# A change to a kernel

A Trainium2 kernel in Tile. Each change is traced through the code before it is run; then its result is given, and at the end why.

## The inputs

From the reference program:

~~~python
D_MODEL = 2048
BATCH = 1
SEQ = 256
DEPTH = 1
CHUNK = 64
MIX_W = D_MODEL // 2
N_BRANCH = 3
LRU_W = MIX_W
LRU_BLOCKS = 16
LRU_BW = LRU_W // LRU_BLOCKS
CONV_W = 4
LRU_C = 8.0
ATT_HEADS = 8
ATT_HD = MIX_W // ATT_HEADS
ATT_LEFT_CHUNKS = 8
ATT_BAND = (ATT_LEFT_CHUNKS + 1) * CHUNK
MAX_REL = 128
N_REL = 2 * MAX_REL + 1
SSM_W = MIX_W
SSM_GROUP = 16
SSM_G = SSM_W // SSM_GROUP
SSM_P = 64
FFN_HIDDEN = -(-8 * D_MODEL // (3 * 256)) * 256
IN_SPLITS = [LRU_W, LRU_W, MIX_W, MIX_W, MIX_W, SSM_W]
IN_W = sum(IN_SPLITS) + N_BRANCH * D_MODEL
NORM_EPS = 1e-6
MASK_VALUE = -1e30
kernel_name = "hybrid_gated_lru_chunkattn_s5_encoder"
~~~

The reference program's inputs, by name, type and shape:

~~~text
x: float32 [1, 256, 2048]
norm_mix_g: float32 [1, 2048]
w_in: float32 [1, 2048, 12288]
gate_bias: float32 [1, 3, 2048]
lru_conv_w: float32 [1, 4, 1024]
lru_conv_b: float32 [1, 1024]
lru_wa: float32 [1, 16, 64, 64]
lru_ba: float32 [1, 1024]
lru_wx: float32 [1, 16, 64, 64]
lru_bx: float32 [1, 1024]
lru_lambda: float32 [1, 1024]
attn_rel_bias: float32 [1, 8, 257]
ssm_a_re: float32 [1, 64, 64]
ssm_a_im: float32 [1, 64, 64]
ssm_b_re: float32 [1, 64, 64, 16]
ssm_b_im: float32 [1, 64, 64, 16]
ssm_c_re: float32 [1, 64, 16, 64]
ssm_c_im: float32 [1, 64, 16, 64]
ssm_d: float32 [1, 1024]
ssm_log_step: float32 [1, 64]
ssm_w_glu: float32 [1, 1024, 2048]
w_branch: float32 [1, 3, 1024, 2048]
w_out: float32 [1, 2048, 2048]
norm_ffn_g: float32 [1, 2048]
w_ffn_gate: float32 [1, 2048, 5632]
w_ffn_up: float32 [1, 2048, 5632]
w_ffn_down: float32 [1, 5632, 2048]
norm_final_g: float32 [2048]
~~~

## The kernel

This version passes the check below. Parts that the changes do not touch are left out, as marked.

~~~python
import math
from contextlib import ExitStack
import numpy as np
import concourse.bass as bass
import concourse.tile as tile
from concourse import mybir
from concourse._compat import with_exitstack
F32 = mybir.dt.float32
F32R = mybir.dt.float32r
BF16 = mybir.dt.bfloat16
I32 = mybir.dt.int32
AF = mybir.ActivationFunctionType
ALU = mybir.AluOpType
AX = mybir.AxisListType
P = 128
S = 256
D = 2048
KT = D // P
MW = 1024
HID = 5632
NH = 8
EPS = 1e-6
MASK = -1e30
UK = 2
RAWB = 4
LEAD = 5
PARTB = 3
AHEAD = 2
WARM = 9
# ... lines 30 to 35 stand in the diff
W_AP = 0.2
W_MIN = 0.15
MAGIC = 12582912.0
LOG2E = 1.4426950408889634
LN2_HI = 0.693359375
LN2_LO = -2.12194440e-4
TWO_PI = 2.0 * math.pi
PI_C1 = 6.28125
PI_C2 = float(np.array([np.float32(TWO_PI - PI_C1).view(np.uint32) & np.uint32(0xFFFFF000)], np.uint32).view(np.float32)[0])
PI_C3 = float(TWO_PI - PI_C1 - PI_C2)
SIN_S = 6.283185005187988
RB_EXT = 384
C_ID = 0
C_IOTA = 128
C_BM = 384
C_CM = 386
C_HPI = 390
C_TINY = 391
C_N = 392
R_G1, R_G2, R_CW, R_CB, R_BA, R_BX, R_LAM, R_D, R_S5 = 0, 16, 32, 64, 72, 80, 88, 96, 104
R_N = 200
class Meter:
    def __init__(self, eng, load, key, weigh):
        self._eng, self._load, self._key, self._weigh = eng, load, key, weigh
    def __getattr__(self, name):
        fn = getattr(self._eng, name)
        def call(*args, **kw):
            self._load[self._key] += self._weigh(name, args, kw)
            return fn(*args, **kw)
        return call
# ... lines 66 to 76 left out
def _weigh_act():
    tables = {AF.Exp: {0}, AF.Tanh: {0, 11}, AF.Gelu_apprx_tanh: {11}, AF.Sin: {9}, AF.Sqrt: {3}}
    now = [3]
    def weigh(name, args, kw):
# ... lines 81 to 83 left out
        if name == "activation":
# ... lines 85 to 88 left out
            if "accum_out" in kw:
# ... lines 90 to 100 left out
):
    nc = tc.nc
    ctx.enter_context(tc.manual_schedule())
    state = {"done": 0}
    load = {"vec": 0.0, "act": 0.0, "pe": 0.0}
    vec = Meter(nc.vector, load, "vec", _weigh_vec)
# ... lines 107 to 110 left out
    w_gate, w_up, w_down = w_ffn_gate[0], w_ffn_up[0], w_ffn_down[0]
    const = ctx.enter_context(tc.tile_pool(name="const", bufs=1))
    wp = ctx.enter_context(tc.tile_pool(name="wp", bufs=3))
    big = ctx.enter_context(tc.tile_pool(name="big", bufs=1))
    tp = ctx.enter_context(tc.tile_pool(name="tp", bufs=2))
    pm = ctx.enter_context(tc.tile_pool(name="pm", bufs=4, space=bass.MemoryType.PSUM))
    ps = ctx.enter_context(tc.tile_pool(name="ps", bufs=2, space=bass.MemoryType.PSUM))
    taken = {"sm": -9}
    def sm(name):
        taken["sm"] = state["done"]
        return ps.tile([P, 512], F32, tag="sm", name=name, bufs=2)
    def sm_free():
        while state["done"] < taken["sm"] + 1:
            yield None
    xa = big.tile([P, 2, D], F32, tag="A", name="xa")
    xf = big.tile([P, KT, S], F32, tag="B", name="xf")
    cst = const.tile([P, C_N], F32, name="cst")
    prm = const.tile([P, R_N], F32, name="prm")
    warm = tp.tile([P, 512], BF16, tag="t", name="warm")
# ... lines 130 to 133 left out
    for _ in range(WARM):
# ... lines 135 to 137 left out
    g1 = prm[:, R_G1:R_G1 + KT]
    def split(dst_hi, dst_lo, src, scale=None):
        if scale is None:
            act.copy(dst_hi, src)
            vec.tensor_sub(dst_lo, src, dst_hi.bitcast(F32))
        else:
            act.activation(dst_hi, src, AF.Identity, scale=scale)
            vec.scalar_tensor_tensor(dst_lo, src, scale, dst_hi.bitcast(F32), ALU.mult, ALU.subtract)
    def rstd_of(dst, ss, scr):
        v, t = scr[:, 0:2], scr[:, 2:4]
        vec.tensor_scalar(v, ss, 1.0 / D, EPS, ALU.mult, ALU.add)
# ... lines 149 to 154 left out
    def expacc(dst, src, tmp):
        xc, kf, r = (tmp[:, i] for i in range(3))
        ki = tmp[:, 3].bitcast(I32)
        vec.tensor_scalar(xc, src, -104.0, 89.0, ALU.max, ALU.min)
# ... lines 159 to 171 left out
    steps = []
    raws, his, los = {}, {}, {}
    on_load, on_step, place = {}, {}, {}
    paired = {}
    late, late_pe = {}, {}
    def later(n, fn):
        late.setdefault(state["done"] + n, []).append(fn)
    def later_pe(n, fn):
        late_pe.setdefault(state["done"] + n, []).append(fn)
    def add_job(src, kt, c0, body, pre=None):
        for k0 in range(0, kt, UK):
            steps.append((src, k0, c0, body, kt, pre if k0 == 0 else None))
    def load_unit(i):
        if i >= len(steps):
# ... lines 186 to 188 left out
        if i in paired:
            return
        src, k0, c0 = steps[i][:3]
        raw = wp.tile([P, UK, 512], F32, tag="raw", name="raw", bufs=RAWB)
        raws[i] = raw
        if i > 1:
            nc.sync.dma_start(
                raw, src[k0 * P:(k0 + UK) * P, c0:c0 + 512].rearrange("(k p) n -> p k n", p=P))
        else:
            for kk in range(UK):
                if i == 0:
                    nc.sync.dma_start(xf[:, kk, :], x_fm[:, kk, :])
                nc.sync.dma_start(raw[:, kk, :], src[(k0 + kk) * P:(k0 + kk + 1) * P, c0:c0 + 512])
    def hi_part(i, kk=slice(None)):
        if i >= len(steps):
            return
        if i not in his:
            if i in place:
                his[i], los[i] = place[i]()
            else:
                his[i] = wp.tile([P, UK, 512], F32R, tag="hi", name="hi", bufs=PARTB)
                los[i] = wp.tile([P, UK, 512], F32R, tag="lo", name="lo", bufs=PARTB)
        if i in paired:
            paired[i].high(i)
        else:
            act.copy(his[i][:, kk, :], raws[i][:, kk, :])
    def lo_part(i, kk=slice(None)):
        if i in paired:
            paired[i].low(i)
        elif i < len(steps):
            vec.tensor_sub(los[i][:, kk, :], raws[i][:, kk, :], his[i][:, kk, :].bitcast(F32))
    def as_body(get_x, evac):
        acc = {}
        def body(i, k0, kt):
            xh, xl = get_x()
            if k0 == 0:
                for h in range(2):
                    acc[h] = pm.tile([P, 512], F32, tag="mm", name="mm")
            hi, lo = his.pop(i), los.pop(i)
            raws.pop(i)
            for kk in range(UK):
                k = k0 + kk
                for h in range(2):
                    hs = slice(h * P, (h + 1) * P)
                    pe.matmul(acc[h], xh[:, k, hs], hi[:, kk, :], start=k == 0, stop=False)
                    pe.matmul(acc[h], xl[:, k, hs], hi[:, kk, :], start=False, stop=False)
                    pe.matmul(acc[h], xh[:, k, hs], lo[:, kk, :], start=False, stop=k == kt - 1)
            if k0 + UK == kt:
                evac(dict(acc))
        return body
    xth = big.tile([P, KT, S], F32R, tag="TH", name="xth")
    xtl = big.tile([P, KT, S], F32R, tag="TL", name="xtl")
    def transpose_tokens(src, kt0, name):
        t = sm(name)
        for i in range(2):
            for h in range(2):
                pe.transpose(t[:, i * S + h * P:i * S + (h + 1) * P], src(h, kt0 + i), ident)
        return t
# ... lines 247 to 252 left out
    def prep_x(c):
        for k in (2 * c, 2 * c + 1):
            split(xth[:, k, :], xtl[:, k, :], xf[:, k, :], g1[:, k:k + 1])
    mix = ctx.enter_context(ExitStack())
    mx = mix.enter_context(tc.tile_pool(name="mx", bufs=1))
# ... lines 258 to 261 left out
    def x_square(i):
        h, q = divmod(i, 2)
        junk = mx.tile([P, MW], F32, tag="bd", name="junk")
        act.activation(junk, xa[:, h, q * MW:(q + 1) * MW], AF.Square, accum_out=ssx[:, h, q:q + 1])
        if i == 3:
            vec.tensor_reduce(ss, ssx, AX.X, ALU.add)
# ... lines 268 to 271 left out
    ready = set()
    def proj_job(off, evac, pre=None):
        def when_normed(acc):
            later(max(1, NORM_STEP + 1 - state["done"]), lambda: evac(acc))
        add_job(w_in, KT, off, as_body(lambda: (xth, xtl), when_normed), pre)
    def fm_evac(name, dst):
        def evac(acc):
            t = tp.tile([P, 2, 512], F32, tag="t", name="tm")
            for h in range(2):
                act.activation(t[:, h, :], acc[h], AF.Identity, scale=rstd[:, h:h + 1])
            def turn():
                for m in (0, 2):
                    tt = transpose_tokens(lambda h, k: t[:, h, k * P:(k + 1) * P], m, "fm_ps")
                    later(1, lambda m=m, tt=tt: act.copy(dst(m), tt.rearrange("p (k s) -> p k s", k=2)))
                later(2, lambda: ready.add(name))
            later_pe(1, turn)
# ... lines 288 to 291 left out
    def lru_dst(hf, i):
        def dst(m):
            if (hf, i) not in lru:
                lru[hf, i] = mx.tile([P, 4, S + 3], F32, tag="m4", name=("xp", "gt")[i], bufs=5)
# ... lines 296 to 305 left out
    def gate_jobs(br):
        def bias():
            if br == 0:
                merged[0] = big.tile([P, 2, D], F32, tag="B", name="merged")
# ... lines 310 to 313 left out
        def pre():
            later_pe(3, bias)
        for n in range(4):
            cs = slice(n * 512, (n + 1) * 512)
# ... lines 318 to 326 left out
    def branch_jobs(br, need):
        for n in range(4):
            cs = slice(n * 512, (n + 1) * 512)
            pre = (lambda: drain(need)) if n == 0 else None
            get = lambda: yt[br]
            tg = {}
            if br == 2:
                def evac_glu(acc, tg=tg):
                    def do():
                        t = tp.tile([P, 2, 512], F32, tag="t", name="tg")
                        for h in range(2):
                            act.activation(t[:, h, :], acc[h], AF.Tanh, scale=0.5)
                        tg[0] = t
                    later(1, do)
                add_job(w_glu, NH, n * 512, as_body(get, evac_glu), pre)
                pre = None
            def evac(acc, n=n, cs=cs, tg=tg):
                def do():
                    g, m = gb[br], merged[0]
                    for h in range(2):
                        if br == 0:
                            vec.scalar_tensor_tensor(m[:, h, cs], m[:, h, cs], 1.0, acc[h], ALU.add, ALU.mult)
                        elif br == 1:
                            vec.scalar_tensor_tensor(g[:, h, cs], g[:, h, cs], 1.0, acc[h], ALU.add, ALU.mult)
                            vec.tensor_add(m[:, h, cs], m[:, h, cs], g[:, h, cs])
                        else:
                            t = tg[0]
                            vec.scalar_tensor_tensor(t[:, h, :], t[:, h, :], 1.0, acc[h], ALU.add, ALU.mult)
                            vec.scalar_tensor_tensor(t[:, h, :], g[:, h, cs], 1.0, t[:, h, :], ALU.add, ALU.mult)
                            vec.scalar_tensor_tensor(m[:, h, cs], t[:, h, :], 0.5, m[:, h, cs], ALU.mult, ALU.add)
                    if br == 1 and n == 3:
                        ready.add("br1")
                    if br == 2:
                        later_pe(1, lambda: merged_transposes(n))
# ... lines 361 to 367 left out
        for k0 in (4 * n, 4 * n + 2):
# ... lines 369 to 383 left out
        def evac_v(acc, hf=hf):
# ... lines 385 to 393 left out
    def gen_lru():
# ... lines 395 to 398 left out
        yield from expacc(e, ab, const.tile([P, 4, 8], F32, name="ea"))
# ... lines 400 to 417 left out
        for hf in range(2):
# ... lines 419 to 426 left out
            for m in range(4):
                j = 4 * hf + m
                act.activation(xc[:, m, :], xp[:, m, 0:S], AF.Identity, bias=prm[:, R_CB + j:R_CB + j + 1],
                               scale=prm[:, R_CW + j:R_CW + j + 1])
            yield 1
            for m in range(4):
                j = 4 * hf + m
                def col(r):
# ... lines 435 to 493 left out
    def gen_att():
# ... lines 495 to 504 left out
        first = True
        for hf in range(2):
# ... lines 507 to 514 left out
            if first:
                yt[1] = tuple(mx.tile([P, NH, S], F32R, tag=f"y{i}", name=f"yb{i}") for i in range(2))
                first = False
            q, k, v = (qkv[n, hf] for n in "qkv")
            for pr in range(2):
# ... lines 520 to 543 left out
                for i in range(2):
                    for w, cs in ((0, slice(0, P)), (1, slice(P, 384))):
                        act.activation(s[:, i, cs], s[:, i, cs], AF.Exp, bias=st[:, 0, w, i:i + 1],
                                       accum_out=st[:, 1, w, i:i + 1])
# ... lines 548 to 563 left out
                for i in range(2):
                    pt = mx.tile([P, 384], F32, tag="pt", name="pt", bufs=2)
                    act.copy(pt, tpss[i][:, :384])
                    pts.append(pt)
# ... lines 568 to 570 left out
                for i in range(2):
# ... lines 572 to 574 left out
                    vs = slice(m * P, (m + 1) * P)
# ... lines 576 to 578 left out
                    ops.append(op)
                yield 1
                for i in range(2):
                    h = 4 * hf + 2 * pr + i
                    split(yt[1][0][:, h, :], yt[1][1][:, h, :], ops[i][:, :S])
# ... lines 584 to 587 left out
    def to_scratch(dst, b0, src):
        st = mx.tile([P, 2, 2, S], F32R, tag="T2", name="stage")
        act.copy(st[:, 0], src)
        yield 0
        vec.tensor_sub(st[:, 1], src, st[:, 0].bitcast(F32))
# ... lines 593 to 596 left out
    def load_bc(b):
        bc = mx.tile([P, 2, 4, S], F32R, tag="bc", name="bc")
        for i, src, order in ((0, sbc, (0, 0, 1)), (1, sbu, (0, 1, 0))):
            for k, part in enumerate(order):
                pool.dma_start(bc[32 * k:32 * k + 32, i], src[part, b].rearrange("(j p) s -> p j s", p=32))
        return bc
    def gen_s5():
# ... lines 604 to 611 left out
        tmp = mx.tile([P, 4, 32], F32, tag="T1", name="eb", bufs=2)
# ... lines 613 to 627 left out
        act.activation(w0, f, AF.Sin, scale=SIN_S)
        act.activation(w1, w1, AF.Sin, bias=hpi, scale=-SIN_S)
# ... lines 630 to 678 left out
        for b in range(NH):
            ct = mx.tile([P, 2, 4, 2, 16], F32, tag="ct", name="ct")
            for g in range(2):
                act.activation(ct[:, :, :, g, :], co[:, :, 4 * b:4 * b + 4, :], AF.Identity,
                               scale=cst[:, C_BM + g:C_BM + g + 1])
            ctv = ct.rearrange("p i j g c -> p i (j g c)")
            ys = []
            for sb in range(2):
# ... lines 687 to 689 left out
                pt = s5["bu"].pop(s)
                cs_, sn, mg = s5["tabs"].pop(s)
                fl = lambda t: t.rearrange("p a b -> p (a b)")
                csb, snb = (fl(t).unsqueeze(1).to_broadcast([P, 2, 512]) for t in (cs_, sn))
                t1 = mx.tile([P, 2, 512], F32, tag="T1", name="t1", bufs=2)
# ... lines 695 to 713 left out
                ys.append(t1)
# ... lines 715 to 717 left out
            for part in range(2):
                for jj in range(4):
                    rs = slice(32 * jj, 32 * jj + 32)
                    pe.matmul(yp[rs, :S], ctv[:, part, rs], ys[jj // 2][:, part, (jj % 2) * S:(jj % 2 + 1) * S],
                              start=part == 0, stop=part == 1)
# ... lines 723 to 726 left out
    def gen_tab():
# ... lines 728 to 730 left out
        for s in range(16):
            while s5["tab"] < s - 1:
                yield None
            cs_ = mx.tile([P, 2, S], F32, tag="cs", name="cs", bufs=2)
            q = mx.tile([P, 2, S], F32, tag="sn", name="sn", bufs=2)
            mg = mx.tile([P, 2, S], F32, tag="mg", name="mg", bufs=2)
            for i in range(2):
                act.activation(mg[:, i, :], iota, AF.Identity, scale=0.0, bias=s5["mag"][:, 2 * s + i:2 * s + i + 1])
                act.activation(q[:, i, :], iota, AF.Identity, scale=s5["f"][:, 2 * s + i:2 * s + i + 1])
# ... lines 740 to 745 left out
            act.activation(q, q, AF.Sin, scale=-SIN_S)
            act.activation(cs_, cs_, AF.Sin, bias=hpi, scale=-SIN_S)
            s5["tabs"][s] = (cs_, q, mg)
            yield 1
    def gen_bu():
        bc = s5["load"]
        for s in range(16):
# ... lines 753 to 757 left out
            pt = ps.tile([P, 2, 512], F32, tag="bu", name="bu", bufs=1)
# ... lines 759 to 771 left out
    def gen_yc():
# ... lines 773 to 775 left out
        yt[2] = tuple(mx.tile([P, NH, S], F32R, tag=f"y{i}", name=f"yc{i}") for i in range(2))
        for b in range(0, NH, 2):
# ... lines 778 to 781 left out
            act.copy(yt[2][0][:, b:b + 2], u[:, b:b + 2])
# ... lines 783 to 787 left out
    held = {}
    def bg_turn(end):
        while load["vec"] + LO_WEIGHT < end + ROOM and load["act"] < end + ROOM_ACT:
            for name in ORDER:
                if name not in bgs or held.get(name, 0) > state["done"]:
# ... lines 793 to 796 left out
                elif h is None or h > 0:
                    held[name] = state["done"] + (h or 1)
                if h is not None:
                    break
            else:
                return
    def drain(name):
        names = {"lru": ("lru",), "att": ("att",), "s5": ("s5", "tab", "bu", "yc")}[name]
        while any(n in bgs for n in names):
            taken["sm"] = -9
            for n in ORDER:
                if n in names and n in bgs and next(bgs[n], "end") == "end":
                    del bgs[n]
    for c in range(8):
        on_load[c] = lambda c=c: load_x(c)
    for i in range(4):
        on_load[8 + i] = lambda i=i: load_xa(i)
        on_step[NORM_STEP - 3 + i] = lambda i=i: x_square(i)
    def load_params():
        nc.sync.dma_start(cst, consts)
        nc.sync.dma_start(prm[:, R_G2:], params[:, R_G2:])
    on_load[12] = load_params
    fx = {}
    ss4 = const.tile([P, 2, 4], F32, name="ss4")
    rstd2 = const.tile([P, 2], F32, name="rstd2")
    def after_mix():
        mix.close()
        fp = ctx.enter_context(tc.tile_pool(name="fp", bufs=1))
        fx["fp"] = fp
        fx["h2"] = tuple(fp.tile([P, KT, S], F32R, tag=t, name=t) for t in ("h2h", "h2l"))
        def residual():
            fx["x2"] = big.tile([P, 2, D], F32, tag="A", name="x2")
            act.dma_start(fx["x2"], x.rearrange("(h p) d -> p h d", p=P))
        later_pe(2, residual)
# ... lines 831 to 837 stand in the diff
        sf = w[:, 1, :].rearrange("p (i s) -> p i s", i=4)
        for i in range(2):
            act.activation(a[:, i], t[:, i * S:(i + 1) * S], AF.Identity, scale=prm[:, R_G2 + k0 + i:R_G2 + k0 + i + 1])
        a11, a21, a12, a22 = a[:, 0, :P], a[:, 0, P:], a[:, 1, :P], a[:, 1, P:]
        def sums():
            act.copy(h2h[:, k0:k0 + 2, :], a)
            vec.tensor_add(sf[:, 0], a21, a22)
            vec.tensor_sub(sf[:, 1], sf[:, 0], a11)
            vec.tensor_sub(sf[:, 2], a11, a21)
            vec.tensor_sub(sf[:, 3], a12, sf[:, 1])
            def low():
                act.copy(fx["sum"][:, k0 // 2, 0], sf)
                vec.tensor_sub(h2l[:, k0:k0 + 2, :], a, h2h[:, k0:k0 + 2, :].bitcast(F32))
                vec.tensor_sub(fx["sum"][:, k0 // 2, 1], sf, fx["sum"][:, k0 // 2, 0].bitcast(F32))
            later(1, low)
        later(1, sums)
    for n in range(4):
        cs = slice(n * 512, (n + 1) * 512)
        def evac_out(acc, n=n, cs=cs):
            def add():
                x2 = fx["x2"]
                for h in range(2):
                    vec.scalar_tensor_tensor(x2[:, h, cs], acc[h], 0.5, x2[:, h, cs], ALU.mult, ALU.add)
                later(1, square)
                later_pe(1, turn)
            def square():
                sq = tp.tile([P, 2, 512], F32, tag="t", name="sq")
                for h in range(2):
                    act.activation(sq[:, h, :], fx["x2"][:, h, cs], AF.Square, accum_out=ss4[:, h, n:n + 1])
                if n == 3:
                    def norm():
                        vec.tensor_reduce(ss, ss4, AX.X, ALU.add)
                        rstd_of(rstd2, ss, scr)
                    later(1, norm)
            def turn():
                for k0 in (4 * n, 4 * n + 2):
                    t = transpose_tokens(lambda h, k: fx["x2"][:, h, k * P:(k + 1) * P], k0, "h2_ps")
                    def parts(k0=k0, t=t):
                        h2h, h2l = fx["h2"]
                        if k0 < 2 * NQ:
                            left_sums(k0, t)
                            return
                        for i in range(2):
                            split(h2h[:, k0 + i, :], h2l[:, k0 + i, :], t[:, i * S:(i + 1) * S],
                                  prm[:, R_G2 + k0 + i:R_G2 + k0 + i + 1])
                    later(1, parts)
            later(1, add)
        add_job(w_out, KT, n * 512, as_body(lambda: mt[0], evac_out), after_mix if n == 0 else None)
    sq3 = const.tile([P, 2, 4], F32, name="sq3")
    at = {}
    parts = ((0, 6), (6, 11))
# ... lines 889 to 924 stand in the diff
                fx["mixed"] = big.tile([P, 2, 2, 2, 512], F32R, tag="TH", name="pmix")
            if not hasattr(self, "raw"):
                self.first = i
# ... lines 928 to 936 stand in the diff
                vec.tensor_sub(self.t[0], self.raw[:, 1:3], self.raw[:, 0:2])
        def high(self, i):
            mixed, raw = fx["mixed"], self.raw
            if i == self.first:
                act.copy(mixed[:, 0, 0], self.t[0])
                act.copy(his[i][:, 0, :], raw[:, 0])
            else:
                act.copy(mixed[:, 1, 0], self.t[1])
                act.copy(his[i], raw[:, 2:4])
        def low(self, i):
            mixed, raw = fx["mixed"], self.raw
            if i == self.first:
                t = tp.tile([P, 2, 512], F32, tag="t", name="mix")
                self.t.append(t)
                vec.tensor_sub(t[:, 0], raw[:, 2], self.t[0][:, 0])
                vec.tensor_sub(t[:, 1], raw[:, 3], t[:, 0])
                vec.tensor_sub(mixed[:, 0, 1], self.t[0], mixed[:, 0, 0].bitcast(F32))
                vec.tensor_sub(los[i][:, 0, :], raw[:, 0], his[i][:, 0, :].bitcast(F32))
            else:
# ... lines 956 to 1026 stand in the diff
            for k0 in k0s:
                tt = transpose_tokens(lambda h, k: b["sg"][:, h, k * P:(k + 1) * P], k0, "at_ps")
# ... lines 1029 to 1103 stand in the diff
    n_res = 8 // UK
    base = len(steps)
    def resident(i):
        q = i // n_res
        if i % n_res == 0:
            pool_, tags = ((big, ("TH", "TL")), (fx["fp"], ("h2h", "h2l")))[q]
            kept.append(tuple(pool_.tile([P, 8, 512], F32R, tag=t, name="res") for t in tags))
        return tuple(t[:, (i % n_res) * UK:(i % n_res + 1) * UK, :] for t in kept[q])
    for i in range(2 * n_res):
        place[base + i] = lambda i=i: resident(i)
    units = []
    cs3 = slice(1536, 2048)
    def finish(h, acc):
        x2 = fx["x2"]
        xv = x2[:, h, cs3]
        sq = tp.tile([P, 2, 512], F32, tag="t", name="sq")
        v, t, w, v2 = (scr3[:, h, i:i + 1] for i in range(4))
        fin = tp.tile([P, 512], F32, tag="t", name="fin")
        for q, vq in ((0, v), (1, v2)):
            qs = slice(q * S, (q + 1) * S)
            vec.tensor_add(xv[:, qs], xv[:, qs], acc[:, qs])
            act.activation(sq[:, 0, qs], xv[:, qs], AF.Square, accum_out=vq)
        vec.tensor_scalar(t, v, 1.0 / D, sq3[:, h, 3:4], ALU.mult, ALU.add)
        vec.tensor_mul(fin[:, :S], xv[:, :S], fx["gf"][:, 0, 1536:1536 + S])
        vec.scalar_tensor_tensor(v, v2, 1.0 / D, t, ALU.mult, ALU.add)
        act.activation(t, v, AF.Sqrt)
        vec.tensor_mul(fin[:, S:], xv[:, S:], fx["gf"][:, 0, 1536 + S:2048])
        r = rstd3[:, h:h + 1]
        vec.reciprocal(r, t)
        vec.scalar_tensor_tensor(w, r, v, r, ALU.mult, ALU.mult)
# ... lines 1134 to 1136 left out
        for on_act, xs, c0 in ((False, x2[:, h, :512], 0), (True, x2[:, h, 1024:1536], 1024),
                               (False, x2[:, h, 512:1024], 512), (True, fin, 1536)):
            if on_act:
                act.activation(xs, xs, AF.Identity, scale=r)
            else:
                vec.tensor_scalar(xs, xs, r, None, ALU.mult)
            nc.sync.dma_start(o[:, c0:c0 + 512], xs)
    def last_body(i, k0, kt):
        ah, al = at[1]
        n0 = len(units)
        units.extend((his[i][:, kk, :], los[i][:, kk, :]) for kk in range(UK))
        todo = [(0, k) for k in range(n0, len(units))]
        if len(units) == kt:
            todo += [(1, k) for k in range(kt)]
        for h, k in todo:
            if k == 0:
                last_acc[h] = pm.tile([P, 512], F32, tag="mm", name="mm")
            hi, lo = units[k]
            hs = slice(h * P, (h + 1) * P)
            pe.matmul(last_acc[h], ah[:, k, hs], hi, start=k == 0, stop=False)
            pe.matmul(last_acc[h], al[:, k, hs], hi, start=False, stop=False)
            pe.matmul(last_acc[h], ah[:, k, hs], lo, start=False, stop=k == kt - 1)
            if k == kt - 1:
                finish(h, last_acc[h])
    last_acc = {}
    add_job(src, kt, 1536, last_body, lambda: act.activation(wsc, cst[:, C_HPI:C_HPI + 1], AF.Sqrt))
# ... lines 1163 to 1166 left out
    for i in range(AHEAD):
        for kk in range(UK):
            k = UK * i + kk
            split(xth[:, k, :], xtl[:, k, :], xf[:, k, :], g1[:, k:k + 1])
            hi_part(i, kk)
            lo_part(i, kk)
    for d in range(len(steps)):
        state["done"] = d
        src, k0, c0, body, kt, pre = steps[d]
# ... lines 1176 to 1178 left out
        if d + LEAD + 1 in paired:
            paired[d + LEAD + 1].load(d + LEAD + 1)
# ... lines 1181 to 1183 left out
        if pre is not None:
            pre()
        if d in on_step:
            on_step[d]()
        for fn in late.pop(d, ()):
            fn()
        body(d, k0, kt)
        for fn in late_pe.pop(d, ()):
            fn()
# ... lines 1193 to 1195 left out
        if d + AHEAD + 1 in paired:
            paired[d + AHEAD + 1].mix(d + AHEAD + 1)
_INS = ["x", "w_in", "gate_bias", "attn_rel_bias", "ssm_w_glu", "w_branch", "w_out",
        "w_ffn_gate", "w_ffn_up", "w_ffn_down", "norm_final_g"]
def _laid_out(inp):
    cols = lambda a: np.asarray(a).reshape(-1, P).T
    step = np.repeat(np.asarray(inp["ssm_log_step"])[0].reshape(32, 2), 64, axis=1)
    params = np.concatenate([cols(a) for a in (
# ... lines 1204 to 1206 left out
    for i, w in enumerate((inp["lru_wa"], inp["lru_wx"])):
# ... lines 1208 to 1219 left out
    x_fm = np.asarray(inp["x"])[0].T.reshape(KT, P, S).transpose(1, 0, 2)
# ... lines 1221 to 1234 left out
def kernel(**inputs):
# ... lines 1236 to 1241 left out
    for name in _INS + list(extra):
        a = np.ascontiguousarray(extra[name] if name in extra else inputs[name])
        arrays[f"in_{name}"] = a
        args.append(nc.dram_tensor(f"in_{name}", a.shape, mybir.dt.from_np(a.dtype), kind="ExternalInput").ap())
    args.append(nc.dram_tensor("out_0", (1, S, D), F32, kind="ExternalOutput").ap())
# ... lines 1247 to 1250 left out
~~~

## The check

Each version is built for the chip and then run in the instruction-level simulator with its race detector on. The run must end, and the outputs must be finite and agree with the reference within bounds. A version can fail by a data race, a semaphore race, a deadlock, NaN or inf, wrong values, a read of memory that it has not written, or a refusal by the build. The simulator fills memory that was never written with NaN and refuses most reads of bytes that still belong to an earlier tile. Tile gives a tile its slot at its first write; tiles of one tag take their slots in the order in which the code first writes them, while other ready work may be reordered; a deadlock over slots is found when the kernel is built.

## Change 1, to the kernel above

~~~diff
--- before.py
+++ after.py
@@ -30,6 +30,9 @@
 NORM_STEP = 13
 NQ = 3
 FFN_ORDER = 'p0 p0 g p1 p1 u p2 p2 u g g g g u u u'
+FIRST_ORDER = 'g g g u u u p0 p0 g p1 p1 g g u u u'
+DOWN_ORDER = ('g g g g u u u u p0 p0 g p1 p1 u p2 p2 g g g g u u u u',
+              'g g g g u u u p0 p0 g p1 p1 u g g g u u u u')
 ROOM = 0.4
 LO_WEIGHT = 1.22
 ROOM_ACT = 1.5
@@ -831,7 +834,7 @@
     def left_sums(k0, t):
         h2h, h2l = fx["h2"]
         if k0 == 0:
-            fx["sum"] = big.tile([P, NQ, 2, 4, P], F32R, tag="B", name="lsum")
+            fx["sum"] = big.tile([P, NQ + 1, 2, 4, P], F32R, tag="B", name="lsum")
             fx["acc"] = fx["fp"].tile([P, 2, 512], F32, name="acc")
         w = tp.tile([P, 2, 512], F32, tag="t", name="lw")
         a = w[:, 0, :].rearrange("p (k s) -> p k s", k=2)
@@ -889,36 +892,9 @@
     def load_gain():
         fx["gf"] = big.tile([P, 2, D], F32, tag="B", name="gf")
         act.dma_start(fx["gf"][:, 0, :], norm_final_g.partition_broadcast(P))
-    def ffn_up(part, n, n0):
-        sg = {}
-        def evac_gate(acc):
-            def do():
-                t = fx["fp"].tile([P, 2, 512], F32, tag="sg", name="sg", bufs=2)
-                for h in range(2):
-                    act.activation(t[:, h, :], acc[h], AF.Silu, scale=rstd2[:, h:h + 1])
-                sg[0] = t
-            later(1, do)
-        def evac_up(acc):
-            kb = 4 * (n - n0)
-            def do():
-                if n == n0:
-                    at[part] = tuple(fx["fp"].tile([P, 24, S], F32R, tag=f"at{i}", name=f"at{i}") for i in range(2))
-                t = sg[0]
-                for h in range(2):
-                    vec.scalar_tensor_tensor(t[:, h, :], acc[h], rstd2[:, h:h + 1], t[:, h, :], ALU.mult, ALU.mult)
-                fx["turn"] = turn
-            def turn(k0s=(0, 2)):
-                for k0 in k0s:
-                    tt = transpose_tokens(lambda h, k: sg[0][:, h, k * P:(k + 1) * P], k0, "at_ps")
-                    v = tt.rearrange("p (k s) -> p k s", k=2)
-                    ks = slice(kb + k0, kb + k0 + 2)
-                    later(1, lambda ks=ks, v=v: split(at[part][0][:, ks, :], at[part][1][:, ks, :], v))
-            later(1, do)
-        add_job(w_gate, KT, n * 512, as_body(lambda: fx["h2"], evac_gate))
-        add_job(w_up, KT, n * 512, as_body(lambda: fx["h2"], evac_up))
     class Pair:
-        def __init__(self, n, q, block):
-            self.n, self.q, self.block = n, q, block
+        def __init__(self, b, p, q, ends):
+            self.b, self.p, self.q, self.ends = b, p, q, ends
         def load(self, i):
             if "raw" not in fx:
                 fx["raw"] = big.tile([P, 2, 4, 512], F32, tag="TL", name="praw")
@@ -928,9 +904,10 @@
                 fx["turns"] = fx.get("turns", 0) + 1
                 self.raw = fx["raw"][:, fx["turns"] % 2]
             two = i - self.first
-            for j, src in enumerate((w_gate, w_up) if two == 0 else (w_up, w_gate)):
-                k = 2 * self.q + two
-                nc.sync.dma_start(self.raw[:, 2 * two + j, :], src[k * P:(k + 1) * P, self.n * 512:(self.n + 1) * 512])
+            for j, col in enumerate((0, 1) if two == 0 else (1, 0)):
+                src, c0 = self.b["cols"][col]
+                k = 2 * self.p + two
+                nc.sync.dma_start(self.raw[:, 2 * two + j, :], src[k * P:(k + 1) * P, c0:c0 + 512])
         def mix(self, i):
             if i == self.first:
                 self.t = [tp.tile([P, 2, 512], F32, tag="t", name="mix")]
@@ -956,71 +933,112 @@
                 vec.tensor_sub(mixed[:, 1, 1], self.t[1], mixed[:, 1, 0].bitcast(F32))
                 vec.tensor_sub(los[i], raw[:, 2:4], his[i].bitcast(F32))
         def body(self, i, k0, kt):
-            b, q = self.block, self.q
-            mixed, lsum = fx["mixed"], fx["sum"]
+            b, p = self.b, self.p
+            mixed = fx["mixed"]
             hi, lo = his.pop(i), los.pop(i)
             def x(kk, h):
-                return tuple(t[:, 2 * q + kk, h * P:(h + 1) * P] for t in fx["h2"])
+                return tuple(t[:, 2 * p + kk, h * P:(h + 1) * P] for t in b["x"]())
             def s(j):
-                return tuple(lsum[:, q, p, j] for p in range(2))
+                lsum = b["sums"](p)
+                return tuple(lsum[:, e, j] for e in range(2))
             def m(t, j):
-                return tuple(mixed[:, t, p, j] for p in range(2))
+                return tuple(mixed[:, t, e, j] for e in range(2))
             if i == self.first:
-                if q == 0:
+                if self.q == 0:
                     b["p5"], b["p1"] = sm("p5"), sm("p1")
                     b["p67"] = ps.tile([P, 2, 512], F32, tag="bu", name="p67", bufs=1)
                 todo = ((b["p5"], s(0), m(0, 0)), (b["p67"][:, 1], s(2), m(0, 1)),
                         (b["p1"], x(0, 0), (hi[:, 0], lo[:, 0])))
             else:
-                if q == 0:
-                    b["d"] = [pm.tile([P, 512], F32, tag="mm", name="mm") for _ in range(4)]
-                d = b["d"]
+                d = accs(b)
                 todo = ((b["p67"][:, 0], s(1), m(1, 0)), (d[2], x(1, 1), m(1, 1)),
                         (d[0], x(1, 0), (hi[:, 1], lo[:, 1])), (d[1], s(3), (hi[:, 0], lo[:, 0])))
             for j, (acc, (xh, xl), (wh, wl)) in enumerate(todo):
-                pe.matmul(acc, xh, wh, start=q == 0, stop=False)
+                alone = j == 0 or i == self.first
+                c = None if alone else (None, 2, 0, 1)[j]
+                start = self.q == 0 if alone else opens(b, c)
+                pe.matmul(acc, xh, wh, start=start, stop=False)
                 pe.matmul(acc, xl, wh, start=False, stop=False)
-                pe.matmul(acc, xh, wl, start=False, stop=q == NQ - 1 and (j == 0 or i == self.first))
-    def ffn_block(part, n, n0):
-        b = {}
-        order = FFN_ORDER.split()
+                pe.matmul(acc, xh, wl, start=False, stop=bool(alone and self.ends))
+    def accs(b):
+        if "d" not in b:
+            t = [pm.tile([P, 512], F32, tag="mm", name="mm") for _ in range(4)]
+            b["d"], b["open"] = [t[0], t[2], t[1], t[3]], set()
+        return b["d"]
+    def opens(b, c):
+        if c in b["open"]:
+            return False
+        b["open"].add(c)
+        return True
+    def seven_block(order, kt, cols, get_x, get_sums, sums, done, pre):
+        b = {"cols": cols, "x": get_x, "sums": get_sums}
+        order = order.split()
+        pairs = sorted({o for o in order if o[0] == "p"})
         after = max(i for i, o in enumerate(order) if o[0] == "p") + 1
-        nxt = {"g": 2 * NQ, "u": 2 * NQ}
+        b["after"] = after
         last = {c: max(i for i, o in enumerate(order) if o == c) for c in "gu"}
-        seen = set()
-        def classic(col, first, final):
+        nxt = [2 * len(pairs)] * 2
+        def classic(col, final):
             def body(i, k0, kt):
-                xh, xl = fx["h2"]
+                xh, xl = b["x"]()
                 hi, lo = his.pop(i), los.pop(i)
                 raws.pop(i)
+                d = accs(b)
                 for kk in range(UK):
                     k = k0 + kk
                     for h in range(2):
-                        acc = b["d"][2 * h + col]
+                        acc = d[2 * h + col]
                         hs = slice(h * P, (h + 1) * P)
-                        pe.matmul(acc, xh[:, k, hs], hi[:, kk, :], start=first and col == 1 and h == 1 and kk == 0,
-                                  stop=False)
+                        pe.matmul(acc, xh[:, k, hs], hi[:, kk, :], start=opens(b, 2 * h + col), stop=False)
                         pe.matmul(acc, xl[:, k, hs], hi[:, kk, :], start=False, stop=False)
-                        pe.matmul(acc, xh[:, k, hs], lo[:, kk, :], start=False,
-                                  stop=final and kk == UK - 1)
+                        pe.matmul(acc, xh[:, k, hs], lo[:, kk, :], start=False, stop=final and kk == UK - 1)
                 if final:
-                    later(1, silu if col == 0 else product)
+                    later(1, lambda: done[col](b))
             return body
-        def silu():
+        def begin():
+            for m, fn in enumerate(sums):
+                later(after + m, lambda fn=fn: fn(b))
+            pre(b)
+        for i, o in enumerate(order):
+            first = begin if i == 0 else None
+            if o[0] == "p":
+                if order[:i].count(o) == 0:
+                    q = pairs.index(o)
+                    pair = Pair(b, q, q, q == len(pairs) - 1)
+                paired[len(steps)] = pair
+                steps.append((None, 0, 0, pair.body, kt, first))
+            else:
+                col = "gu".index(o)
+                src, c0 = cols[col]
+                steps.append((src, nxt[col], c0, classic(col, i == last[o]), kt, first))
+                nxt[col] += 2
+    def sum1(b):
+        t, u = fx["fp"].tile([P, 2, 512], F32, tag="sg", name="sg", bufs=2), fx["acc"]
+        b["sg"] = t
+        act.copy(t[:, 0], b["p1"])
+        vec.tensor_add(u[:, 0], t[:, 0], b["p67"][:, 0])
+    def sum2(b):
+        t, u = b["sg"], fx["acc"]
+        vec.tensor_add(t[:, 1], u[:, 0], b["p67"][:, 1])
+        vec.tensor_add(u[:, 0], u[:, 0], b["p5"])
+    def sum3(b):
+        vec.tensor_add(fx["acc"][:, 1], b["sg"][:, 1], b["p5"])
+    def ffn_block(part, n, n0, n1):
+        def silu(b):
             t = b["sg"]
             for h in range(2):
                 vec.tensor_add(t[:, h, :], t[:, h, :], b["d"][2 * h])
                 act.activation(t[:, h, :], t[:, h, :], AF.Silu, scale=rstd2[:, h:h + 1])
-        def product():
+        def product(b):
             t, u = b["sg"], fx["acc"]
             for h in range(2):
                 vec.tensor_add(u[:, h, :], u[:, h, :], b["d"][2 * h + 1])
             for h in range(2):
                 vec.scalar_tensor_tensor(t[:, h, :], u[:, h, :], rstd2[:, h:h + 1], t[:, h, :], ALU.mult, ALU.mult)
-            fx["turn"] = turn
-            if n == n0 + parts[part][1] - parts[part][0] - 1:
+            fx["turn"] = lambda k0s=(0, 2): turn(b, k0s)
+            if n == n1 - 1:
                 later_pe(1, fx.pop("turn"))
-        def turn(k0s=(0, 2)):
+        def turn(b, k0s):
             kb = 4 * (n - n0)
             if part not in at:
                 at[part] = tuple(fx["fp"].tile([P, 24, S], F32R, tag=f"at{i}", name=f"at{i}") for i in range(2))
@@ -1029,75 +1047,103 @@
                 v = tt.rearrange("p (k s) -> p k s", k=2)
                 ks = slice(kb + k0, kb + k0 + 2)
                 later(1, lambda ks=ks, v=v: split(at[part][0][:, ks, :], at[part][1][:, ks, :], v))
-        def sum1():
-            t, u = fx["fp"].tile([P, 2, 512], F32, tag="sg", name="sg", bufs=2), fx["acc"]
-            b["sg"] = t
-            act.copy(t[:, 0], b["p1"])
-            vec.tensor_add(u[:, 0], t[:, 0], b["p67"][:, 0])
-        def sum2():
-            t, u = b["sg"], fx["acc"]
-            vec.tensor_add(t[:, 1], u[:, 0], b["p67"][:, 1])
-            vec.tensor_add(u[:, 0], u[:, 0], b["p5"])
-        def sum3():
-            vec.tensor_add(fx["acc"][:, 1], b["sg"][:, 1], b["p5"])
-        for i, o in enumerate(order):
-            pre = None
-            if i == 0:
-                def pre():
-                    def turns():
-                        t = fx.pop("turn", None)
-                        if t is not None:
-                            t((0,))
-                            later_pe(1, lambda: t((2,)))
-                    later_pe(after + 2, turns)
-                    for m, fn in enumerate((sum1, sum2, sum3)):
-                        later(after + m, fn)
-            if o[0] == "p":
-                if order[:i].count(o) == 0:
-                    pair = Pair(n, int(o[1]), b)
-                paired[len(steps)] = pair
-                steps.append((None, 0, 0, pair.body, KT, pre))
-            else:
-                col = "gu".index(o)
-                k0 = nxt[o]
-                nxt[o] += 2
-                first = o not in seen
-                seen.add(o)
-                steps.append(((w_gate, w_up)[col], k0, n * 512, classic(col, first, i == last[o]), KT, pre))
+        def pre(b):
+            def turns():
+                t = fx.pop("turn", None)
+                if t is not None:
+                    t((0,))
+                    later_pe(1, lambda: t((2,)))
+            later_pe(b["after"] + 2, turns)
+        seven_block(FIRST_ORDER if n == 0 else FFN_ORDER, KT, [(w_gate, n * 512), (w_up, n * 512)],
+                    lambda: fx["h2"], lambda p: fx["sum"][:, p], (sum1, sum2, sum3), (silu, product), pre)
+    def down_block(part, c, n0, n1):
+        src = w_down[n0 * 512:n1 * 512]
+        order = DOWN_ORDER[part]
+        n_pairs = len({o for o in order.split() if o[0] == "p"})
+        cg, cu = (slice((c + i) * 512, (c + i + 1) * 512) for i in range(2))
+        def sum_a(b):
+            x2, u = fx["x2"], fx["acc"]
+            act.copy(u[:, 0], b["p1"])
+            vec.tensor_add(x2[:, 0, cg], x2[:, 0, cg], u[:, 0])
+            vec.tensor_add(u[:, 0], u[:, 0], b["p67"][:, 0])
+        def sum_b(b):
+            x2, u = fx["x2"], fx["acc"]
+            vec.tensor_add(u[:, 1], u[:, 0], b["p67"][:, 1])
+            vec.tensor_add(x2[:, 1, cg], x2[:, 1, cg], u[:, 1])
+        def sum_c(b):
+            u = fx["acc"]
+            for h in range(2):
+                vec.tensor_add(u[:, h], u[:, h], b["p5"])
+        def sum_d(b):
+            vec.tensor_add(fx["x2"][:, :, cu], fx["x2"][:, :, cu], fx["acc"])
+        def done(col):
+            def fn(b):
+                x2 = fx["x2"]
+                cs = (cg, cu)[col]
+                for h in range(2):
+                    vec.tensor_add(x2[:, h, cs], x2[:, h, cs], b["d"][2 * h + col])
+                if part == 1:
+                    later(1, lambda: square_down(c + col))
+            return fn
+        def left(p):
+            ah, al = at[part]
+            w = tp.tile([P, 2, 512], F32, tag="t", name="lw")
+            a = w[:, 0, :].rearrange("p (k s) -> p k s", k=2)
+            sf = w[:, 1, :].rearrange("p (i s) -> p i s", i=4)
+            ks = slice(2 * p, 2 * p + 2)
+            vec.tensor_add(a, ah[:, ks, :].bitcast(F32), al[:, ks, :].bitcast(F32))
+            a11, a21, a12, a22 = a[:, 0, :P], a[:, 0, P:], a[:, 1, :P], a[:, 1, P:]
+            vec.tensor_add(sf[:, 0], a21, a22)
+            vec.tensor_sub(sf[:, 1], sf[:, 0], a11)
+            vec.tensor_sub(sf[:, 2], a11, a21)
+            vec.tensor_sub(sf[:, 3], a12, sf[:, 1])
+            def low():
+                if p < 2:
+                    t = fx["fp"].tile([P, 2, 4, P], F32R, tag="sg", name="dsum", bufs=2)
+                else:
+                    t = fx["sum"][:, NQ]
+                dsum[part, p] = t
+                act.copy(t[:, 0], sf)
+                vec.tensor_sub(t[:, 1], sf, t[:, 0].bitcast(F32))
+            later(1, low)
+        def pre(b):
+            if c == 0:
+                for p in range(n_pairs):
+                    later(2 + 2 * p, lambda p=p: left(p))
+                if part == 1:
+                    later_pe(2, load_gain)
+        seven_block(order, 4 * (n1 - n0), [(src, c * 512), (src, (c + 1) * 512)], lambda: at[part],
+                    lambda p: dsum[part, p], (sum_a, sum_b, sum_c, sum_d), (done(0), done(1)), pre)
+    dsum = {}
+    def square_down(c):
+        x2 = fx["x2"]
+        cs = slice(c * 512, (c + 1) * 512)
+        sq = tp.tile([P, 2, 512], F32, tag="t", name="sq")
+        for h in range(2):
+            act.activation(sq[:, h, :], x2[:, h, cs], AF.Square, accum_out=sq3[:, h, c:c + 1])
+        def scale():
+            for h in range(2):
+                vec.tensor_mul(x2[:, h, cs], x2[:, h, cs], fx["gf"][:, 0, cs])
+                if c == 2:
+                    vec.tensor_reduce(sq3[:, h, 3:4], sq3[:, h, 0:3], AX.X, ALU.add)
+                    vec.tensor_scalar(sq3[:, h, 3:4], sq3[:, h, 3:4], 1.0 / D, EPS, ALU.mult, ALU.add)
+        later(1, scale)
     for part, (n0, n1) in enumerate(parts):
         for n in range(n0, n1):
-            if n == 0:
-                ffn_up(part, n, n0)
-            else:
-                ffn_block(part, n, n0)
-        for c in range(4):
-            cs = slice(c * 512, (c + 1) * 512)
-            src, kt = w_down[n0 * 512:n1 * 512], 4 * (n1 - n0)
-            if part == 1 and c == 3:
-                break
-            def evac_down(acc, part=part, c=c, cs=cs):
+            ffn_block(part, n, n0, n1)
+        src, kt = w_down[n0 * 512:n1 * 512], 4 * (n1 - n0)
+        down_block(part, 0, n0, n1)
+        if part == 0:
+            down_block(part, 2, n0, n1)
+        else:
+            def evac_down(acc):
                 def add():
                     x2 = fx["x2"]
                     for h in range(2):
-                        vec.tensor_add(x2[:, h, cs], x2[:, h, cs], acc[h])
-                    if part == 1:
-                        later(1, square)
-                def square():
-                    x2 = fx["x2"]
-                    sq = tp.tile([P, 2, 512], F32, tag="t", name="sq")
-                    for h in range(2):
-                        act.activation(sq[:, h, :], x2[:, h, cs], AF.Square, accum_out=sq3[:, h, c:c + 1])
-                    later(1, scale)
-                def scale():
-                    x2 = fx["x2"]
-                    for h in range(2):
-                        vec.tensor_mul(x2[:, h, cs], x2[:, h, cs], fx["gf"][:, 0, cs])
-                        if c == 2:
-                            vec.tensor_reduce(sq3[:, h, 3:4], sq3[:, h, 0:3], AX.X, ALU.add)
-                            vec.tensor_scalar(sq3[:, h, 3:4], sq3[:, h, 3:4], 1.0 / D, EPS, ALU.mult, ALU.add)
+                        vec.tensor_add(x2[:, h, 1024:1536], x2[:, h, 1024:1536], acc[h])
+                    later(1, lambda: square_down(2))
                 later(1, add)
-            add_job(src, kt, c * 512, as_body(lambda part=part: at[part], evac_down),
-                    (lambda: later_pe(2, load_gain)) if part == 1 and c == 0 else None)
+            add_job(src, kt, 1024, as_body(lambda: at[1], evac_down))
     rstd3 = const.tile([P, 2], F32, name="rstd3")
     scr3 = const.tile([P, 2, 4], F32, name="scr3")
     kept = []
~~~

### Trace

1. The hunks in order.
 - Constants: `FIRST_ORDER` and two `DOWN_ORDER` strings.
 - `left_sums`: `lsum` in `big` tag "B" grows to `NQ + 1` entries.
 - `ffn_up` is removed.
 - `Pair`: takes `b, p, q, ends`; its columns come from `b["cols"]`, its sums from `b["sums"]`.
 - `accs`/`opens`: four "mm" PSUM tiles and per-accumulator start flags.
 - `seven_block`: a general step list with `begin`.
 - `ffn_block`: uses it and now covers n = 0.
 - `down_block`: uses "sm", "bu", "mm", `fx["acc"]`, `dsum` tiles of tag "sg", and `lw` tiles of `tp` tag "t".
 - `square_down` and the part loop follow.

2. Do the orders cover K? `FIRST_ORDER` has two pairs, so `nxt` = 4, with 6 g and 6 u: 4 + 12 = 16 = KT. `FFN_ORDER` has 6 + 2·5 = 16. `DOWN_ORDER[0]` has 6 + 2·9 = 24 = 4·6, and `DOWN_ORDER[1]` has 4 + 2·8 = 20 = 4·5. All agree.

3. Tag "B": `lsum` is 4·2·4·128·4 = 16384 bytes, and `xf` in the same tag is 16·256·4 = 16384. The slot does not grow. `gf` takes it in part 1. Entry `[:, NQ]` is written only for p = 2, and part 1 has two pairs, so its last read is in part 0.

4. Can the first block load its pairs over tiles still in use? Let F be its first step. `load` runs at `d + LEAD + 1`, six ahead, and p0 stands at F+6. The load is thus issued at F, after the last w_out body at F-1. `h2` k 12..15 is split at late F+2 and first read at F+11. `rstd2` is made at F+2 and read at F+13. These orders hold.

5. PSUM starts. `opens(b, c)` gives True once per index, and each index is its own "mm" bank. With `FFN_ORDER`, the second p0 step opens 2, 0 and 1, and the first u opens 3. In the down blocks, g opens 0 and 2 and u opens 1 and 3. The Trainium skill's PSUM page says `first_mm` clears the bits of a whole bank, so separate banks are what is needed. `p67` is two banks, each started by its own q == 0 matmul. Every `d` tile is last written by a classic step whose `final` sets stop.

6. In FIRST_ORDER `after` = 11 and the last g is 12, so `sum3` and `silu` both fall at late F+13. Does `silu` overwrite `sg[:, 1]` before `sum3` reads it? `begin` appends `sum3` at F, while `silu` is appended at F+12. `sum3` comes first, so this closes.

7. Algebra of the down sums. In FFN: gate h0 = p1 + d0, gate h1 = p1+p67[0]+p67[1] + d2, up h0 = p1+p67[0]+p5 + d1, up h1 = the gate h1 sum + p5 + d3. `sum_a` adds p1 to x2 h0, `sum_b` adds u1 to h1, and `sum_c`/`sum_d` give the other two. They are identical. In part 1 `sum_d` is at 15 and `done(0)` at 16, so the square at 17 sees complete data.

8. "sm" and "sg". The last FFN block ends at E and its `turn` runs at PE E+2, with splits at E+3. The down block starts at E+1. `left(0)` reads k 0..1, old data. `dsum[0,0]` and `dsum[0,1]` take the two "sg" slots at relative steps 3 and 5, when both older `sg` tiles have had their last readers emitted. `p5` and `p1` are written at step 8 (part 0) or 7 (part 1), after the transposes are read. This closes.

9. `tp` tag "t": the pool has `bufs=2`, and no printed tile of the tag overrides it. Who holds it in a down block?
 - `left(p)` writes `lw` at late 2+2p. `low` reads `sf`, half of that tile, at late 3+2p.
 - `mix(i)` writes `self.t[0]` at the end of step i-3.
 - `low(i)` for the first step of the pair first-writes a second `mix` tile: `vec.tensor_sub(t[:, 0], raw[:, 2], self.t[0][:, 0])`. It reads `self.t[0]` again afterwards for `mixed[:, 0, 1]`.
 The prologue primes indices 0 and 1, so `lo_part` for i falls in step i-2. Whether it stands before or after the `late` calls is in omitted lines, so both places are traced.

10. `lo_part` after `late`, part 0, p0 at 8. Late 5 releases `lw` of p = 1, and the end of 5 writes mix A. Late 6 is `left(2)`, writing `lw` 2. Then `low(8)` first-writes mix B. Mix A is live, being read by that same write and after it. `lw` 2 is live until its `vec.tensor_sub(t[:, 1], sf, ...)` at late 7. Three live tiles meet two slots.

11. `lo_part` before `late`. In part 0 mix B comes before `lw` 2 and fits. In part 1, with p0 at 7, `left(1)` writes `lw` 1 at late 4 and the end of 4 writes mix A. Early in step 5 `low(7)` first-writes mix B, while `lw` 1's reader waits for late 5. Again there are three tiles for two slots. Each placement has one block that overfills the tag.

12. Does that lock? Mix B can start only when `lw` is released. The releasing `vec.tensor_sub` stands behind it in the code and on the same Vector engine. The kernel enters `tc.manual_schedule()`. If that keeps the written order per engine, the Vector queue waits for its own later instruction. If ready work may pass the blocked write, the `sf` readers run first (their `dsum` destination is free) and the slot opens. The pacing by `later`, `load` and `LEAD` is built around written order.

13. Compare the earlier uses of tag "t". The two `left_sums` tiles of one n = 0 turn fill exactly two slots, and `sq` comes one step before them. Pairs in `FFN_ORDER` also hold at most two, with no `lw` near them. So the unchanged code never needs a third tile there.

14. Other places. `raw` alternates by turn: down p2 loads at step 8, after p0's last read at step 7. `pmix` gives way to the resident tiles long after the last pair. `at[1]` is first written after the last read of `at[0]`. `square_down` uses tag "t" only after the pairs.

15. Weighing. Arithmetic, PSUM groups, coverage and the reuse of "sg", "sm", "B", "TH" and "TL" all close. The one fault met is the third live tile of tag "t" in a down block. It is a slot cycle found at build if written order binds, and harmless if the readers may move ahead. The forecast leans to a deadlock, with a pass as the strong alternative.

Verdict before the run: it deadlocks (chance of passing: 45 in 100).

### Result

The version deadlocked.

~~~text
DeadlockException: Deadlock detected!
Tile mix_9289 (needed by I-9290, InstTensorTensor from kernel.py::67) is waiting for a slot of tag 't' of pool 'tp' (bufs=2); all of that tag's slots are held by lw_9271, mix_9263.
If the tiles on a line above must be live at the same time, raise bufs= for their tag or give some of them another tag.
  line 1293, in kernel: with _tile.TileContext(nc, schedule_with_timeline_sim=True) as tc:
~~~

## Trying a fix

Step 10 found it: with `lo_part` after `late`, `mix_9263` is mix A, `lw_9271` is `left(2)`'s tile and `mix_9289` is mix B, in part 0. The written order binds. A repair must release the third `lw` before `low(8)`, so `left` must start earlier.

~~~diff
--- before.py
+++ after.py
@@ -1110,5 +1110,5 @@
             if c == 0:
                 for p in range(n_pairs):
-                    later(2 + 2 * p, lambda p=p: left(p))
+                    later(1 + 2 * p, lambda p=p: left(p))
                 if part == 1:
                     later_pe(2, load_gain)
~~~

In part 0, `lw` 2 is now written at late 5 and released at late 6, before `low(8)` first-writes mix B; the tag holds two tiles. In part 1 the `lw` tiles are gone by late 4, before mix A. The `dsum` tiles take their "sg" slots at 2 and 4, and the last turn, at relative step 1, already reads the older `sg`. A later fault in the down blocks, not reached before, is the remaining risk. Chance of passing: 82 in 100.

The patched version passed the check.

The run confirms that starting `left` one step earlier removes the slot cycle; the patched version was not run on a chip. `lo_part` after `late` stands in left-out lines, so that placement was inferred from the message and the pass agrees with it. The patch cures the fault: no added wait, no larger `bufs`, no part of the change given up. That `left` must start earlier was too strict: the message itself names a larger `bufs` or another tag as further ways out, which were not tried.

## Why change 1 failed

A tag has as many slots as its `bufs`, each granted at a tile's first write. If that write waits for a reader that is ordered behind it, no slot can open. The rule comes from the checker's stated behaviour, and the build enforces it. Before the change the down projection used plain jobs, so no `lw` could meet a pair's mix tiles, and the FFN blocks' pairs ran without `lw`.

On a chip. The build stops while the instructions are being ordered, so no program exists and nothing reaches a chip.

The trace in hindsight. The forecast of a deadlock was right, and step 10 decided it. Step 11 was a conditional case that the order of the tiles in the message rules out: it would have written `lw` before mix A. The result also settles step 12's open doubt: the `sf` readers did not move ahead to free the slot. Steps 9 to 11 rested on the omitted lines that place `lo_part`. The closures on PSUM starts, K coverage and the "sg", "sm" and "B" tiles (steps 2, 3, 5 and 8) agree with the patched version, which passed with those orders, starts and tile declarations unchanged; its `left` calls only take the "sg" slots one step earlier.

To carry over. When a change adds delayed callbacks that allocate from a tag already used by a software pipeline, list for each step which tiles of that tag are live, including the pipeline's tiles written ahead, and compare the peak with `bufs`. Check also whether the reader that frees a slot stands behind the write that waits for it.
